# Moving the block sums of the output projection's Strassen–Winograd product from compute engines into accumulating DMAs, with signs rearranged so every sum is an addition

A Trainium2 kernel in Tile, reviewed for correctness before it was run.

## The reference

~~~python
import math
import jax, jax.numpy as jnp
from jax import lax
import numpy as np
D_MODEL = 1024
BATCH = 1
SEQ = 1024
DEPTH = 1
CHUNK = 64
N_MIXERS = 2
EXPAND = 2
D_INNER = EXPAND * D_MODEL
SC_WIDTH = 3
SSD_HEAD_DIM = 64
SSD_HEADS = D_INNER // SSD_HEAD_DIM
SSD_GROUPS = 8
SSD_HPG = SSD_HEADS // SSD_GROUPS
SSD_STATE = 128
SSD_CONV = 4
SSD_XBC = D_INNER + 2 * SSD_GROUPS * SSD_STATE
SSD_IN = D_INNER + SSD_XBC + SSD_HEADS
N_SC_LAYERS = (DEPTH + N_MIXERS - 1) // N_MIXERS
N_SSD_LAYERS = DEPTH // N_MIXERS
EPS = 1e-6
kernel_name = "hybrid_shortconv_ssd_sandwich"
def rms_norm(x, g):
    xf = x.astype(jnp.float32)
    y = xf * lax.rsqrt(jnp.mean(xf * xf, axis=-1, keepdims=True) + EPS)
    return (y * g.astype(jnp.float32)).astype(x.dtype)
def causal_dwconv(u, w):
    width, ch = w.shape
    return lax.conv_general_dilated(
        u, w[:, None, :].astype(u.dtype), window_strides=(1,),
        padding=[(width - 1, 0)], dimension_numbers=("NWC", "WIO", "NWC"),
        feature_group_count=ch)
def short_conv_mixer(u, w_in, conv_w, w_out):
    z, bg, cg, v = jnp.split(u @ w_in.astype(u.dtype), 4, axis=-1)
    y = bg * causal_dwconv(cg * v, conv_w) * jax.nn.silu(z)
    return y @ w_out.astype(u.dtype)
def ssd_chunked(x, dt, a, bm, cm):
    bsz, seqlen = x.shape[0], x.shape[1]
    nc = seqlen // CHUNK
    x = x.astype(jnp.float32).reshape(bsz, nc, CHUNK, SSD_GROUPS, SSD_HPG, SSD_HEAD_DIM)
    dt = dt.reshape(bsz, nc, CHUNK, SSD_GROUPS, SSD_HPG)
    a = a.reshape(SSD_GROUPS, SSD_HPG)
    bm = bm.astype(jnp.float32).reshape(bsz, nc, CHUNK, SSD_GROUPS, SSD_STATE)
    cm = cm.astype(jnp.float32).reshape(bsz, nc, CHUNK, SSD_GROUPS, SSD_STATE)
    a_cum = jnp.cumsum(dt * a, axis=2)
    xdt = x * dt[..., None]
    ac = jnp.moveaxis(a_cum, 2, -1)
    seg = ac[..., :, None] - ac[..., None, :]
    mask = jnp.tril(jnp.ones((CHUNK, CHUNK), dtype=bool))
    decay = jnp.exp(jnp.where(mask, seg, -jnp.inf))
    cb = jnp.einsum("bclgn,bcsgn->bcgls", cm, bm)
    y_diag = jnp.einsum("bcgkls,bcsgkp->bclgkp", cb[:, :, :, None] * decay, xdt)
    decay_states = jnp.exp(a_cum[:, :, -1:] - a_cum)
    states = jnp.einsum("bclgn,bclgk,bclgkp->bcgkpn", bm, decay_states, xdt)
    chunk_decay = jnp.exp(a_cum[:, :, -1])
    def step(h, inp):
        s, d = inp
        return h * d[..., None, None] + s, h
    h0 = jnp.zeros((bsz, SSD_GROUPS, SSD_HPG, SSD_HEAD_DIM, SSD_STATE), jnp.float32)
    _, h_prev = lax.scan(step, h0, (jnp.moveaxis(states, 1, 0), jnp.moveaxis(chunk_decay, 1, 0)))
    h_prev = jnp.moveaxis(h_prev, 0, 1)
    y_off = jnp.einsum("bclgn,bcgkpn,bclgk->bclgkp", cm, h_prev, jnp.exp(a_cum))
    return (y_diag + y_off).reshape(bsz, seqlen, SSD_HEADS, SSD_HEAD_DIM)
def ssd_mixer(u, w_in, conv_w, conv_b, dt_bias, a_log, d_skip, norm_w, w_out):
    bsz, seqlen, _ = u.shape
    proj = u @ w_in.astype(u.dtype)
    z = proj[..., :D_INNER]
    xbc = proj[..., D_INNER:D_INNER + SSD_XBC]
    dt_raw = proj[..., D_INNER + SSD_XBC:]
    xbc = jax.nn.silu(causal_dwconv(xbc, conv_w) + conv_b.astype(u.dtype))
    gn = SSD_GROUPS * SSD_STATE
    xs = xbc[..., :D_INNER]
    bm = xbc[..., D_INNER:D_INNER + gn]
    cm = xbc[..., D_INNER + gn:]
    dt = jax.nn.softplus(dt_raw.astype(jnp.float32) + dt_bias.astype(jnp.float32))
    a = -jnp.exp(a_log.astype(jnp.float32))
    y = ssd_chunked(xs, dt, a, bm, cm)
    y = y + d_skip.astype(jnp.float32)[:, None] * xs.astype(jnp.float32).reshape(
        bsz, seqlen, SSD_HEADS, SSD_HEAD_DIM)
    yg = (y.reshape(bsz, seqlen, D_INNER) * jax.nn.silu(z.astype(jnp.float32)))
    yg = yg.reshape(bsz, seqlen, SSD_GROUPS, D_INNER // SSD_GROUPS)
    yg = yg * lax.rsqrt(jnp.mean(yg * yg, axis=-1, keepdims=True) + EPS)
    yg = yg.reshape(bsz, seqlen, D_INNER) * norm_w.astype(jnp.float32)
    return yg.astype(u.dtype) @ w_out.astype(u.dtype)
def setup_inputs(seed: int = 0) -> dict:
    key = jax.random.key(seed)
    ks = jax.random.split(key, 16)
    f32 = jnp.float32
    x = jax.random.normal(ks[0], (BATCH, SEQ, D_MODEL), f32)
    pre_norm = 1.0 + 0.02 * jax.random.normal(ks[1], (DEPTH, D_MODEL), f32)
    post_norm = 1.0 + 0.02 * jax.random.normal(ks[2], (DEPTH, D_MODEL), f32)
    sc_w_in = jax.random.normal(ks[3], (N_SC_LAYERS, D_MODEL, 4 * D_INNER), f32) * D_MODEL ** -0.5
    sc_conv_w = jax.random.normal(ks[4], (N_SC_LAYERS, SC_WIDTH, D_INNER), f32) * SC_WIDTH ** -0.5
    sc_w_out = jax.random.normal(ks[5], (N_SC_LAYERS, D_INNER, D_MODEL), f32) * D_INNER ** -0.5
    ssd_w_in = jax.random.normal(ks[6], (N_SSD_LAYERS, D_MODEL, SSD_IN), f32) * D_MODEL ** -0.5
    ssd_conv_w = jax.random.normal(ks[7], (N_SSD_LAYERS, SSD_CONV, SSD_XBC), f32) * SSD_CONV ** -0.5
    ssd_conv_b = 0.01 * jax.random.normal(ks[8], (N_SSD_LAYERS, SSD_XBC), f32)
    dt0 = jnp.exp(jax.random.uniform(ks[9], (N_SSD_LAYERS, SSD_HEADS), f32,
                                     math.log(1e-3), math.log(1e-1)))
    ssd_dt_bias = dt0 + jnp.log(-jnp.expm1(-dt0))
    ssd_a_log = jnp.log(jax.random.uniform(ks[10], (N_SSD_LAYERS, SSD_HEADS), f32, 1.0, 16.0))
    ssd_d_skip = 1.0 + 0.1 * jax.random.normal(ks[11], (N_SSD_LAYERS, SSD_HEADS), f32)
    ssd_norm = 1.0 + 0.02 * jax.random.normal(ks[12], (N_SSD_LAYERS, D_INNER), f32)
    ssd_w_out = jax.random.normal(ks[13], (N_SSD_LAYERS, D_INNER, D_MODEL), f32) * D_INNER ** -0.5
    return {"x": x, "pre_norm": pre_norm, "post_norm": post_norm,
            "sc_w_in": sc_w_in, "sc_conv_w": sc_conv_w, "sc_w_out": sc_w_out,
            "ssd_w_in": ssd_w_in, "ssd_conv_w": ssd_conv_w, "ssd_conv_b": ssd_conv_b,
            "ssd_dt_bias": ssd_dt_bias, "ssd_a_log": ssd_a_log, "ssd_d_skip": ssd_d_skip,
            "ssd_norm": ssd_norm, "ssd_w_out": ssd_w_out}
def reference(x, pre_norm, post_norm, sc_w_in, sc_conv_w, sc_w_out, ssd_w_in, ssd_conv_w,
              ssd_conv_b, ssd_dt_bias, ssd_a_log, ssd_d_skip, ssd_norm, ssd_w_out):
    h = x
    for i in range(DEPTH):
        u = rms_norm(h, pre_norm[i])
        j = i // N_MIXERS
        if i % N_MIXERS == 0:
            m = short_conv_mixer(u, sc_w_in[j], sc_conv_w[j], sc_w_out[j])
        else:
            m = ssd_mixer(u, ssd_w_in[j], ssd_conv_w[j], ssd_conv_b[j], ssd_dt_bias[j],
                          ssd_a_log[j], ssd_d_skip[j], ssd_norm[j], ssd_w_out[j])
        h = h + rms_norm(m, post_norm[i])
    return h
_drawn_inputs = setup_inputs
def setup_inputs(seed=0):
    import zlib
    import numpy as np
    out = dict(_drawn_inputs(seed))
    spreads = {}
    factors = {}
    for name, (base, spread) in spreads.items():
        noise = np.random.default_rng([zlib.crc32(name.encode()), seed]).standard_normal(out[name].shape)
        drawn = base * np.exp(spread * noise) if base else spread * noise
        out[name] = __import__('jax').numpy.asarray(drawn.astype(out[name].dtype))
    for name, factor in factors.items():
        out[name] = (out[name] * factor).astype(out[name].dtype)
    return out
~~~

## The kernel before

This version passed the check below.

~~~python
from contextlib import ExitStack
import concourse.bass as bass
import concourse.tile as tile
from concourse import mybir
from concourse.masks import make_identity
from concourse._compat import with_exitstack
F32 = mybir.dt.float32
F32R = mybir.dt.float32r
BF16 = mybir.dt.bfloat16
AF = mybir.ActivationFunctionType
ALU = mybir.AluOpType
EPS = 1e-6
WARM = 14
@with_exitstack
def kernel_body(
    ctx: ExitStack,
    tc: tile.TileContext,
    x: bass.AP,
    pre_norm: bass.AP,
    post_norm: bass.AP,
    w_in: bass.AP,
    conv_w: bass.AP,
    w_out: bass.AP,
    out: bass.AP,
):
    nc = tc.nc
    P = 128
    _, L, D = x.shape
    CI = w_out.shape[1]
    NT = L // P
    NK = D // P
    NC = CI // P
    HB = 512
    NE = D // HB
    TAPS = conv_w.shape[1]
    KH = NK // 2
    TH = NT // 2
    Z, BG, CG, V = 0, 1, 2, 3
    assert L == 2 * HB and D == 2 * HB and NK == NT == 8
    xf = x.rearrange("b l d -> (b l) d")
    of = out.rearrange("b l d -> (b l) d")
    wiv = w_in[0].rearrange("(k p) n -> p k n", p=P)
    wov = w_out[0].rearrange("(c p) n -> p c n", p=P)
    const = ctx.enter_context(tc.tile_pool(name="const", bufs=1))
    small = ctx.enter_context(tc.tile_pool(name="small", bufs=2))
    up = ctx.enter_context(tc.tile_pool(name="up", bufs=7))
    wp = ctx.enter_context(tc.tile_pool(name="wp", bufs=3))
    raw = ctx.enter_context(tc.tile_pool(name="raw", bufs=3))
    psum = ctx.enter_context(tc.tile_pool(name="psum", bufs=8, space=bass.MemoryType.PSUM))
    dram = ctx.enter_context(tc.tile_pool(name="dram", bufs=1, space=bass.MemoryType.DRAM))
    ctx.enter_context(tc.manual_schedule())
    def bank(name):
        return psum.tile([P, HB], F32, tag="bank", name=name)
    def flat(t):
        return t.rearrange("p a b -> p (a b)")
    ident = const.tile([P, P], F32, tag="ident", name="ident")
    eps_t = const.tile([P, 1], F32, tag="eps_t", name="eps_t")
    cw = const.tile([P, TAPS * NC], F32, tag="cw", name="cw")
    CH = NC // 2
    SK = {"c": 0, "e": 1, "f": 2, "d": 3}
    TK = {"d": 0, "e": 1, "g": 2, "c": 3}
    y_d = dram.tile([P, NC, L], F32, tag="y_d", name="y_d")
    s_d = dram.tile([P, 4, CH, HB], F32, tag="s_d", name="s_d")
    t_d = dram.tile([P, 4, CH, HB], F32, tag="t_d", name="t_d")
    def rstd_start(ss, name, n=1):
        sd = small.tile([P, n], F32, tag=f"sd{n}", name=f"sd_{name}")
        nc.scalar.activation(sd, ss, AF.Sqrt, bias=eps_t)
        return sd, ss, name, n
    def rstd_finish(started, more=EPS):
        sd, ss, name, n = started
        def col(tag):
            return small.tile([P, n], F32, tag=f"{tag}{n}", name=f"{tag}_{name}")
        ve, r0, nt, hr, rs = (col(tag) for tag in ("ve", "r0", "nt", "hr", "rs"))
        nc.vector.tensor_scalar(ve, ss, more, None, op0=ALU.add)
        nc.vector.reciprocal(r0, sd)
        nc.vector.tensor_scalar(hr, r0, -0.5, None, op0=ALU.mult)
        if n == 1:
            nc.vector.scalar_tensor_tensor(nt, r0, ve, r0, op0=ALU.mult, op1=ALU.mult)
        else:
            nc.vector.tensor_mul(nt, r0, r0)
            nc.vector.tensor_mul(nt, nt, ve)
        nc.vector.scalar_tensor_tensor(rs, nt, 3.0, hr, op0=ALU.subtract, op1=ALU.mult)
        return rs
    PAIRS = [(c, tys) for c in range(NC) for tys in ((CG, V), (Z, BG))]
    raws, sums, wt = {}, {}, {}
    def fetch(p, rows=(0, 1)):
        if p >= len(PAIRS):
            return
        c, tys = PAIRS[p]
        if p not in raws:
            raws[p] = raw.tile([P, 2, NK, P], F32, tag="raw", name=f"raw_{p}")
        for n in rows:
            c0 = tys[n] * CI + c * P
            nc.sync.dma_start(raws[p][:, n], wiv[:, :, c0 : c0 + P])
    def add_s(p, part):
        if p >= len(PAIRS):
            return
        r = raws[p]
        a11, a12, a21, a22 = (flat(r[:, n, k * KH : (k + 1) * KH]) for n in (0, 1) for k in (0, 1))
        if part == 0:
            sums[p] = raw.tile([P, 4, HB], F32, tag="sum", name=f"sum_{p}", bufs=1)
        s = sums[p]
        if part == 0:
            nc.gpsimd.tensor_add(s[:, 1], a21, a22)
            nc.gpsimd.tensor_sub(s[:, 0], s[:, 1], a11)
        else:
            nc.gpsimd.tensor_sub(s[:, 2], a11, a21)
            nc.gpsimd.tensor_sub(s[:, 3], a12, s[:, 0])
    def split(src, hi, lo):
        nc.scalar.copy(hi, src)
        nc.vector.tensor_sub(lo, src, hi.bitcast(F32))
    def split_w(p, part):
        if p >= len(PAIRS):
            return
        n = 2 * HB if part < 3 else HB
        tag = "w8" if part < 3 else "w4"
        if p == 1 and part == 1:
            t = raw.tile([P, 2, n], F32R, tag="raw", name=f"w{part}_{p}")
        else:
            t = wp.tile([P, 2, n], F32R, tag=tag, name=f"w{part}_{p}", bufs=3 if part < 3 else 2)
        if part == 0:
            src = flat(raws[p][:, 0])
        elif part == 3:
            src = flat(raws[p][:, 1, KH:])
        else:
            src = flat(sums[p][:, 2 * (part - 1) : 2 * part])
        split(src, t[:, 0], t[:, 1])
        wt[p, part] = t
    WHERE = {"a": (0, 0), "b": (0, HB), "c": (1, 0), "e": (1, HB), "d": (2, 0), "f": (2, HB), "g": (3, 0)}
    ORDER = "abcedfg"
    UH, UL = {}, {}
    def new_u(i):
        u = up.tile([P, 2, KH, HB], F32R, tag="u", name=f"u_{i}")
        UH[i], UL[i] = u[:, 0], u[:, 1]
    for i in ORDER[:-1]:
        new_u(i)
    banks = {}
    def product(p, i, ks=None):
        part, off = WHERE[i]
        w = wt[p, part]
        which = {"b": "y", "e": "v", "f": "v"}.get(i, "x")
        first = i in "abe"
        if first and (p, which) not in banks:
            banks[p, which] = bank(f"p{which}_{p}")
        ps = banks[p, which]
        for k in range(KH) if ks is None else ks:
            hi = w[:, 0, off + k * P : off + (k + 1) * P]
            lo = w[:, 1, off + k * P : off + (k + 1) * P]
            last = k == KH - 1
            nc.tensor.matmul(ps, lo, UH[i][:, k], start=first and k == 0, stop=False, skip_group_check=True)
            nc.tensor.matmul(ps, hi, UL[i][:, k], start=False, stop=False, skip_group_check=True)
            nc.tensor.matmul(ps, hi, UH[i][:, k], start=False, stop=last, skip_group_check=True)
    sn, cvs = {}, {}
    def snap(p, i):
        t = snp.tile([P, HB], F32, tag="sn", name=f"sn{i}_{p}", bufs=5)
        nc.scalar.copy(t, banks[p, "v" if i == "e" else "x"])
        sn[p, i] = t
    def tap(c, j):
        i = j * NC + c
        return cw[:, i : i + 1]
    def after(p, i):
        c = p // 2
        x_, v_ = banks[p, "x"], banks.get((p, "v"))
        if i in "ace":
            snap(p, i)
        if i == "b":
            t = sn[p, "a"]
            nc.vector.tensor_add(t, banks[p, "y"], t)
        elif i == "c" and p % 2:
            nc.scalar.activation(sn[p, "a"], sn[p, "a"], AF.Silu)
        elif i == "d":
            t = sn[p, "e"]
            nc.vector.tensor_add(t, x_, t)
            if p % 2:
                nc.gpsimd.tensor_mul(t, t, cvs[c][:, HB:])
        elif i == "f":
            t = sn[p, "c"]
            nc.vector.tensor_add(t, v_, t)
            if p % 2:
                nc.scalar.activation(t, t, AF.Silu)
                nc.gpsimd.tensor_mul(cvs[c][:, HB:], t, sn[p, "e"])
            else:
                nc.gpsimd.tensor_mul(gpad[:, TAPS - 1 + HB :], t, sn[p, "e"])
        elif i == "g":
            if p % 2:
                cv = cvs[c][:, :HB]
                nc.vector.tensor_mul(cv, x_, cv)
                nc.vector.tensor_mul(cv, cv, sn[p, "a"])
                y_done(c, cvs.pop(c))
            else:
                nc.vector.tensor_mul(gpad[:, TAPS - 1 : TAPS - 1 + HB], x_, sn[p, "a"])
                conv(c)
    done = {}
    def y_done(c, cv):
        nc.sync.dma_start(y_d[:, c], cv)
        done[c] = cv
    def fetch_s(c):
        if c >= CH:
            done[c] = done[c], raw.tile([P, 4, HB], F32, tag="raw", name=f"s_{c}")
            nc.sync.dma_start(flat(done[c][1][:, :2]), y_d[:, c - CH])
    def add_y(c):
        if c < CH:
            cv = done.pop(c)
            t = tmp.tile([P, HB], F32, tag="s3", name=f"s3_{c}")
            nc.vector.tensor_sub(t, cv[:, :HB], cv[:, HB:])
            nc.sync.dma_start(s_d[:, SK["d"], c], t)
        else:
            cv, t = done.pop(c)
            nc.vector.tensor_add(t[:, 1], t[:, 1], cv[:, HB:])
            nc.vector.tensor_sub(t[:, 0], t[:, 1], t[:, 0])
            nc.vector.tensor_sub(t[:, 2], cv[:, :HB], t[:, 0])
            nc.sync.dma_start(s_d[:, :3, c - CH], t[:, :3])
    ts = {}
    def fetch_t(j):
        ts[j] = raw.tile([P, 4, HB], F32, tag="raw", name=f"t_{j}")
        nc.sync.dma_start(ts[j].rearrange("p (k e) d -> p k (e d)", k=2), wov[:, j :: CH])
    def add_t(j, eng):
        t = ts.pop(j)
        eng.tensor_sub(t[:, 1], t[:, 1], t[:, 0])
        eng.tensor_sub(t[:, 3], t[:, 3], t[:, 1])
        eng.tensor_sub(t[:, 0], t[:, 3], t[:, 0])
        eng.tensor_sub(t[:, 2], t[:, 2], t[:, 3])
        nc.sync.dma_start(t_d[:, :, j], t)
    idle = small.tile([P, P], F32, tag="idle", name="idle", bufs=1)
    nc.vector.memset(idle, 0.0)
    nc.gpsimd.memset(eps_t, EPS)
    make_identity(nc, ident)
    mixed = ExitStack()
    snp = mixed.enter_context(tc.tile_pool(name="snp", bufs=1, reuse_waits="tile"))
    head = ExitStack()
    hp = head.enter_context(tc.tile_pool(name="head", bufs=1, reuse_waits="tile"))
    xa = hp.tile([P, TH, D], F32, tag="xa", name="xa")
    bt = flat(xa).rearrange("p (q k l) -> p q k l", q=2, k=KH)
    xb = up.tile([P, TH, D], F32, tag="u", name="xb")
    xs = [xa[:, t] for t in range(TH)] + [xb[:, t] for t in range(TH)]
    rows = wp.tile([P, 2 + TH, P], F32, tag="w4", name="rows", bufs=2)
    grow, cw_rows = rows[:NK, 0], rows[: TAPS * NC, 1]
    junk = wp.tile([P, D], F32, tag="w4", name="junk", bufs=2)
    sq = small.tile([P, NT], F32, tag="sq", name="sq", bufs=1)
    gcol = small.tile([P, NK], F32, tag="gcol", name="gcol", bufs=1)
    dg = rows[:, 2:]
    def load_x(t):
        nc.sync.dma_start(xs[t], xf[t * P : (t + 1) * P, :])
    nc.scalar.dma_start(grow, pre_norm.rearrange("a (k p) -> (a k) p", p=P))
    for t in range(TH):
        load_x(t)
    raws[0] = raw.tile([P, 2, NK, P], F32, tag="raw", name="raw_0")
    warm = small.tile([P, 1], F32, tag="sd1", name="warm")
    nc.scalar.activation(warm, eps_t, AF.Sqrt)
    pw = bank("pw")
    def stir(n):
        for _ in range(n):
            nc.tensor.matmul(pw[:, :P], idle, idle, start=True, stop=True, skip_group_check=True)
    def square(t):
        out = flat(raws[0][:, 0]) if t == 0 else junk
        nc.scalar.activation(out, xs[t], AF.Square, scale=D ** -0.5, accum_out=sq[:, t : t + 1])
    def square_v(t):
        nc.vector.scalar_tensor_tensor(
            flat(UL["e"][:, :2]), xs[t], 1.0 / D, xs[t], op0=ALU.mult, op1=ALU.mult, accum_out=sq[:, t : t + 1]
        )
    def pre_rstd(ts):
        return rstd_finish(rstd_start(sq[:, ts[0] : ts[-1] + 1], f"pre{ts[0]}", len(ts)))
    pk = {}
    def turn(k, t):
        if (k, t // TH) not in pk:
            pk[k, t // TH] = bank(f"pk_{k}_{t // TH}")
        dst = pk[k, t // TH][:, t % TH * P : (t % TH + 1) * P]
        src = xs[t][:, k * P : (k + 1) * P]
        if t < TH:
            nc.tensor.matmul(dst, src, dg[:, t], start=True, stop=True, skip_group_check=True)
        else:
            nc.tensor.transpose(dst, src, ident)
    def col(k):
        return xb[:, :, k * P : (k + 1) * P]
    def by_tile(a):
        return a.rearrange("p (t l) -> p t l", t=TH)
    def high(i, kk, src, k):
        nc.scalar.activation(UH[i][:, kk], src, AF.Copy, scale=gcol[:, k : k + 1])
    def low(i, kk, src, k):
        nc.vector.scalar_tensor_tensor(
            UL[i][:, kk], src, gcol[:, k : k + 1], UH[i][:, kk].bitcast(F32), op0=ALU.mult, op1=ALU.subtract
        )
    plain_w = {}
    def high_plain(p, n):
        plain_w[p, n] = wp.tile([P, 2, D], F32R, tag="w8", name=f"wn{n}_{p}", bufs=3)
        nc.scalar.copy(plain_w[p, n][:, 0], flat(raws[p][:, n]))
    def low_plain(p, n):
        t = plain_w[p, n]
        nc.vector.tensor_sub(t[:, 1], flat(raws[p][:, n]), t[:, 0].bitcast(F32))
    def plain(p, n, half, part, kks=range(4), first=None, last=None):
        i = "abef"[2 * half + part]
        if (p, n, half) not in banks:
            banks[p, n, half] = bank(f"pp_{p}_{n}_{half}")
        ps, w = banks[p, n, half], plain_w[p, n]
        first = part == 0 if first is None else first
        last = part == 1 if last is None else last
        for j, kk in enumerate(kks):
            k = part * KH + kk
            hi, lo = (w[:, h, k * P : (k + 1) * P] for h in (0, 1))
            end = last and j == len(kks) - 1
            nc.tensor.matmul(ps, hi, UH[i][:, kk], start=first and j == 0, stop=False, skip_group_check=True)
            nc.tensor.matmul(ps, lo, UH[i][:, kk], start=False, stop=False, skip_group_check=True)
            nc.tensor.matmul(ps, hi, UL[i][:, kk], start=False, stop=end, skip_group_check=True)
    def plain_snap(p, n):
        t = snp.tile([P, HB], F32, tag="sn", name=f"sp{n}_{p}", bufs=5)
        nc.scalar.copy(t, banks[p, n, 0])
        sn[p, n] = t
    def plain_add(p, n):
        nc.vector.tensor_add(sn[p, n], banks[p, n, 1], sn[p, n])
    def rebuild(q, js=range(4)):
        for j in js:
            ks = slice(j, j + 1)
            i = "ab"[q]
            nc.gpsimd.tensor_add(bt[:, q, ks], UH[i][:, ks].bitcast(F32), UL[i][:, ks].bitcast(F32))
    stir(WARM)
    for t in range(TH):
        square(t)
        if t == 0:
            fetch(0)
            for t2 in range(TH, NT):
                load_x(t2)
            fetch(1)
            nc.sync.dma_start(cw_rows, conv_w[0].rearrange("t (c p) -> (t c) p", p=P))
            fetch(2)
        rs = pre_rstd([t])
        nc.vector.tensor_scalar(dg[:, t], ident, rs, None, op0=ALU.mult)
        for k in range(NK - 1 if t < 2 else KH):
            turn(k, t)
        if t == 0:
            pg = pw[:, P : P + NK]
            nc.tensor.transpose(pg, grow, ident[:NK, :NK])
        if t == 1:
            nc.vector.tensor_copy(gcol, pg)
            stir(2)
    high_plain(0, 0)
    low_plain(0, 0)
    def read_k(k):
        i, kk = "ab"[k // KH], k % KH
        high(i, kk, pk[k, 0], k)
        low(i, kk, pk[k, 0], k)
    for k in range(KH):
        read_k(k)
    high_plain(0, 1)
    low_plain(0, 1)
    for k in range(KH):
        plain(0, 0, 0, 0, [k], first=k == 0)
        for t in (2, 3) if k < KH - 1 else range(TH):
            turn(k + KH, t)
    read_k(4)
    square(TH)
    square_v(TH + 1)
    plain_snap(0, 0)
    plain(0, 1, 0, 0)
    for k in (5, 6, 7):
        read_k(k)
    plain_snap(0, 1)
    plain(0, 0, 0, 1)
    plain(0, 1, 0, 1)
    rebuild(0, [0, 1])
    square_v(TH + 3)
    split_w(1, 0)
    square(TH + 2)
    rs2 = pre_rstd(list(range(TH, NT)))
    for j in range(TH):
        x2 = xs[TH + j]
        if j % 2:
            nc.vector.tensor_scalar(x2, x2, rs2[:, j : j + 1], None, op0=ALU.mult)
        else:
            nc.scalar.activation(x2, x2, AF.Copy, scale=rs2[:, j : j + 1])
    hold = small.tile([P, 1], F32, tag="hold", name="hold", bufs=1)
    nc.gpsimd.tensor_copy(hold, xs[NT - 1][:, :1])
    add_s(1, 0)
    rebuild(0, [2, 3])
    add_s(1, 1)
    rebuild(1)
    pc = bank("pcw")
    nc.tensor.transpose(pc[:, : TAPS * NC], cw_rows, ident[: TAPS * NC, : TAPS * NC])
    nc.scalar.copy(cw, pc[:, : TAPS * NC])
    def turn2(kk):
        for k in (kk + KH, kk):
            for t in range(TH, NT):
                turn(k, t)
    def second(kk):
        t1, t2 = col(kk), col(kk + KH)
        p12, p22 = pk[kk, 1], pk[kk + KH, 1]
        g1, g2 = gcol[:, kk : kk + 1], gcol[:, kk + KH : kk + KH + 1]
        nc.vector.scalar_tensor_tensor(t1, by_tile(p12), g1, by_tile(bt[:, 0, kk]), op0=ALU.mult, op1=ALU.subtract)
        high("f", kk, p22, kk + KH)
        nc.vector.scalar_tensor_tensor(t2, by_tile(p22), g2, t1, op0=ALU.mult, op1=ALU.subtract)
        nc.scalar.copy(by_tile(UH["e"][:, kk]), t1)
        low("f", kk, p22, kk + KH)
        nc.vector.tensor_sub(by_tile(UL["e"][:, kk]), t1, by_tile(UH["e"][:, kk]).bitcast(F32))
    def plain_late(kk, part):
        for n in (0, 1):
            plain(0, n, 1, part, [kk], first=part == 1 and kk == 0, last=part == 0 and kk == KH - 1)
    product(1, "b", (0, 1))
    turn2(0)
    second(0)
    product(1, "b", (2, 3))
    sn[1, "a"] = snp.tile([P, HB], F32, tag="sn", name="sna_1", bufs=5)
    nc.scalar.copy(sn[1, "a"], banks[1, "y"])
    product(1, "a", (0, 1))
    turn2(1)
    second(1)
    product(1, "a", (2, 3))
    plain_late(0, 1)
    turn2(2)
    second(2)
    nc.vector.tensor_add(sn[1, "a"], banks[1, "x"], sn[1, "a"])
    split_w(1, 3)
    plain_late(0, 0)
    plain_late(1, 1)
    turn2(3)
    second(3)
    split_w(1, 1)
    plain_late(1, 0)
    for kk in (2, 3):
        for part in (1, 0):
            plain_late(kk, part)
    def cols4(q, j):
        ks = slice((q * KH + 2 * j) * P, (q * KH + 2 * j + 2) * P)
        return xb[:, :, ks].rearrange("p t (k l) -> p k t l", k=2)
    def halves(a, j):
        return a[:, 2 * j : 2 * j + 2].rearrange("p k (t l) -> p k t l", t=TH)
    def t_halves(i, src):
        hi, lo = ((lambda j, u=u: halves(u[i], j)) for u in (UH, UL))
        return (
            lambda j: nc.scalar.copy(hi(j), src(j)),
            lambda j: nc.vector.tensor_sub(lo(j), src(j), hi(j).bitcast(F32)),
        )
    def t_split(i, src):
        hi, lo = t_halves(i, src)
        for j in range(2):
            hi(j)
            lo(j)
    def t_sub(q):
        for j in range(2):
            b, t2 = halves(bt[:, q], j), cols4(1, j)
            if q == 0:
                nc.vector.tensor_sub(b, t2, b)
            else:
                nc.vector.tensor_sub(b, b, t2)
    t_split("c", lambda j: cols4(1, j))
    t_sub(0)
    split_w(1, 2)
    t_split("d", lambda j: halves(bt[:, 0], j))
    product(1, "c")
    snap(1, "c")
    t_sub(1)
    new_u("g")
    product(1, "e")
    snap(1, "e")
    product(1, "d")
    g_hi, g_lo = t_halves("g", lambda j: halves(bt[:, 1], j))
    g_hi(0)
    g_lo(0)
    g_hi(1)
    nc.vector.tensor_add(sn[1, "e"], banks[1, "x"], sn[1, "e"])
    g_lo(1)
    product(1, "f")
    product(1, "g")
    split_w(2, 0)
    plain_add(0, 0)
    plain_add(0, 1)
    nc.vector.tensor_add(sn[1, "c"], banks[1, "v"], sn[1, "c"])
    head.close()
    tmp = mixed.enter_context(tc.tile_pool(name="tmp", bufs=1, reuse_waits="tile"))
    gpad = tmp.tile([P, TAPS - 1 + L], F32, tag="gpad", name="gpad")
    nc.gpsimd.memset(gpad[:, : TAPS - 1], 0.0)
    add_s(2, 0)
    add_s(2, 1)
    fetch(3)
    def conv(c):
        cv = tmp.tile([P, L], F32, tag="cv", name=f"cv_{c}", bufs=2)
        nc.scalar.activation(cv, gpad[:, :L], AF.Copy, scale=tap(c, 0))
        for j in range(1, TAPS):
            nc.vector.scalar_tensor_tensor(
                cv, gpad[:, j : j + L], tap(c, j), cv, op0=ALU.mult, op1=ALU.add
            )
        cvs[c] = cv
    def first_chunk(i):
        if i == "":
            g = gpad[:, TAPS - 1 : TAPS - 1 + HB]
            nc.scalar.copy(g, banks[0, 0, 0])
            nc.vector.tensor_mul(g, banks[0, 1, 0], g)
            nc.vector.tensor_mul(gpad[:, TAPS - 1 + HB :], sn[0, 0], sn[0, 1])
            split_w(2, 1)
            conv(0)
            nc.gpsimd.tensor_mul(cvs[0][:, HB:], cvs[0][:, HB:], sn[1, "e"])
        elif i == "a":
            split_w(2, 2)
        elif i == "b":
            cv = cvs[0]
            nc.scalar.activation(sn[1, "c"], sn[1, "c"], AF.Silu)
            nc.scalar.activation(sn[1, "a"], sn[1, "a"], AF.Silu)
            nc.gpsimd.tensor_mul(cv[:, HB:], cv[:, HB:], sn[1, "c"])
            split_w(2, 3)
        elif i == "c":
            cv = cvs.pop(0)
            nc.vector.tensor_mul(cv[:, :HB], banks[1, "x"], cv[:, :HB])
            nc.vector.tensor_mul(cv[:, :HB], sn[1, "a"], cv[:, :HB])
            y_done(0, cv)
    OUT = [(i, h) for i in ORDER for h in (0, 1)]
    UNITS = [(side, i, h) for i, h in OUT for side in "uy"]
    CQ = CH // 2
    fetched, OP = [], {}
    def fetch_unit():
        n = len(fetched)
        if n >= len(UNITS):
            return
        side, i, h = UNITS[n]
        js = slice(h * CQ, (h + 1) * CQ)
        far = slice(CH + h * CQ, CH + (h + 1) * CQ)
        if side == "u":
            plain_u = {"a": wov[:, js, :HB], "b": wov[:, far, :HB], "f": wov[:, far, HB:]}
            src = plain_u[i] if i in plain_u else t_d[:, TK[i], js]
        else:
            plain_y = {"a": y_d[:, js, :HB], "b": y_d[:, far, :HB], "g": y_d[:, far, HB:]}
            src = plain_y[i] if i in plain_y else s_d[:, SK[i], js]
        tag, bufs = ("sum", 1) if n % 4 == 3 else ("raw", 3)
        r = raw.tile([P, CQ, HB], F32, tag=tag, name=f"r{side}_{i}{h}", bufs=bufs)
        nc.sync.dma_start(r, src)
        fetched.append(r)
    def split_unit():
        n = len(OP)
        if n >= len(UNITS):
            return
        side, i, h = UNITS[n]
        t = up.tile([P, 2, CQ, HB], F32R, tag="u", name=f"o{side}_{i}{h}")
        for q in (slice(0, CQ // 2), slice(CQ // 2, CQ)):
            split(flat(fetched[n][:, q]), flat(t[:, 0, q]), flat(t[:, 1, q]))
        OP[side, i, h] = t
    END = len(PAIRS) - 1
    TODO = {p: p // 2 - 2 for p in range(4, 4 + 2 * CH - 2, 2)}
    TODO[2 * CH + 1] = CH - 1
    first_chunk("")
    for p in range(2, len(PAIRS)):
        q, prev = p + 1, p // 2 - 1
        for i in ORDER:
            product(p, i)
            after(p, i)
            if p == 2:
                first_chunk(i)
            if i == "a" and p < END:
                add_s(q, 0)
                if p in TODO:
                    fetch_t(TODO[p])
                if p % 2 == 0 and p > 2:
                    fetch_s(prev)
                if p + 2 <= END:
                    fetch(p + 2)
            if p == END - 1 and i in "cd":
                fetch_unit()
            if p == END:
                if i in "abcdg":
                    split_unit()
                    fetch_unit()
            elif i == "b":
                split_w(q, 0)
                add_s(q, 1)
                if p in TODO:
                    add_t(TODO[p], nc.gpsimd if p % 2 else nc.vector)
                if p == 3 or p % 2 == 0 and p > 2:
                    add_y(prev)
            elif i == "e":
                split_w(q, 1)
            elif i == "f":
                split_w(q, 2)
            elif i == "g":
                split_w(q, 3)
    fetch_s(NC - 1)
    add_y(NC - 1)
    mixed.close()
    p2 = ctx.enter_context(tc.tile_pool(name="p2", bufs=1, reuse_waits="tile"))
    fetch_unit()
    gpost = wp.tile([P, D], F32, tag="w4", name="gpost", bufs=2)
    nc.sync.dma_start(gpost, post_norm.broadcast_to([P, D]))
    xr = wp.tile([P, 2, D], F32, tag="w8", name="xr", bufs=3)
    gx = wp.tile([P, TH, HB], F32, tag="w8", name="gx", bufs=3)
    acc = p2.tile([P, 3, TH, HB], F32, tag="acc", name="acc")
    jk = p2.tile([P, HB], BF16, tag="jk", name="jk")
    so = small.tile([P, NT, NE], F32, tag="so", name="so", bufs=1)
    C11, C12, C22 = (acc[:, j] for j in range(3))
    ob = {}
    def out_mm(i, h, q):
        which = i if i == "b" else "v" if i in "ef" else "x"
        if (which, q) not in ob:
            ob[which, q] = bank(f"po_{which}{q}")
        ps, u, y = ob[which, q], OP["u", i, h], OP["y", i, h]
        for k in range(CQ):
            hi, lo = (y[:, z, k, q * P : (q + 1) * P] for z in (0, 1))
            first, last = i in "abe" and h == 0 and k == 0, h == 1 and k == CQ - 1
            nc.tensor.matmul(ps, lo, u[:, 0, k], start=first, stop=False, skip_group_check=True)
            nc.tensor.matmul(ps, hi, u[:, 1, k], start=False, stop=False, skip_group_check=True)
            nc.tensor.matmul(ps, hi, u[:, 0, k], start=False, stop=last, skip_group_check=True)
    def halves_of(t):
        q = t % TH
        return (C11[:, q], C12[:, q]) if t < TH else (ob["x", q], C22[:, q])
    def norm_square(t, e):
        nc.scalar.activation(jk, halves_of(t)[e], AF.Square, scale=D ** -0.5, accum_out=so[:, t, e : e + 1])
    def load_res(t):
        nc.sync.dma_start(xr[:, t % 2], xf[t * P : (t + 1) * P, :])
    def store(t, e, src):
        nc.sync.dma_start(of[t * P : (t + 1) * P, e * HB : (e + 1) * HB], src)
    sums_of = {}
    def early_half(t):
        e = 0 if t < TH else 1
        norm_square(t, e)
        o = halves_of(t)[e]
        nc.vector.tensor_mul(o, o, gpost[:, e * HB : (e + 1) * HB])
        sums_of[t] = small.tile([P, 1], F32, tag="ss", name=f"ss_{t}", bufs=NT)
        nc.vector.tensor_scalar(sums_of[t], so[:, t, e : e + 1], EPS, None, op0=ALU.add)
    def finish(t):
        early = 0 if t < TH else 1
        late = 1 - early
        o, r = halves_of(t), xr[:, t % 2].rearrange("p (e d) -> p e d", e=NE)
        gl = gpost[:, late * HB : (late + 1) * HB]
        ss, sl = sums_of[t], so[:, t, late : late + 1]
        sd = small.tile([P, 1], F32, tag="sd1", name=f"sd_post{t}")
        nc.scalar.activation(sd, sl, AF.Sqrt, bias=ss)
        if t < TH:
            rs = rstd_finish((sd, sl, f"post{t}", 1), ss)
            z = o[late]
            nc.vector.scalar_tensor_tensor(z, z, rs, gl, op0=ALU.mult, op1=ALU.mult)
            nc.gpsimd.tensor_add(z, z, r[:, late])
        else:
            z = gx[:, t - TH]
            nc.vector.tensor_mul(z, o[late], gl)
            rs = rstd_finish((sd, sl, f"post{t}", 1), ss)
            nc.vector.scalar_tensor_tensor(z, z, rs, r[:, late], op0=ALU.mult, op1=ALU.add)
            store(t, late, z)
        nc.vector.scalar_tensor_tensor(o[early], o[early], rs, r[:, early], op0=ALU.mult, op1=ALU.add)
        store(t, early, o[early])
        if t < TH:
            store(t, late, z)
    def combine(i, q):
        x_, v_ = ob["x", q], ob.get(("v", q))
        if i == "a":
            nc.scalar.copy(C11[:, q], x_)
        elif i == "b":
            nc.vector.tensor_add(C11[:, q], ob["b", q], C11[:, q])
            early_half(q)
        elif i == "c":
            nc.scalar.copy(C12[:, q], x_)
        elif i == "e":
            nc.scalar.copy(C22[:, q], v_)
        elif i == "d":
            nc.vector.tensor_add(C22[:, q], x_, C22[:, q])
            early_half(q + TH)
        elif i == "f":
            nc.vector.tensor_add(C12[:, q], v_, C12[:, q])
            norm_square(q, 1)
        else:
            norm_square(q + TH, 0)
    def finish_row(t):
        finish(t)
        if t + 2 < NT:
            load_res(t + 2)
    for n, (i, h) in enumerate(OUT[:-2]):
        if (i, h) == ("f", 0):
            load_res(0)
            load_res(1)
        for q in range(TH):
            out_mm(i, h, q)
        for _ in "uy":
            split_unit()
            fetch_unit()
        if h == 1:
            for q in range(TH):
                combine(i, q)
                if i == "f" and q > 0:
                    finish_row(q - 1)
    finish_row(TH - 1)
    assert len(OP) == len(UNITS)
    for q in range(TH):
        for h in (0, 1):
            out_mm("g", h, q)
        combine("g", q)
        finish_row(q + TH)
_INS = ["x", "pre_norm", "post_norm", "sc_w_in", "sc_conv_w", "sc_w_out"]
def kernel(**inputs):
    import numpy as np
    import concourse.bacc as bacc
    from concourse.bass_utils import run_bass_kernel_spmd
    nc = bacc.Bacc("TRN2", target_bir_lowering=False, num_devices=1)
    arrays, args = {}, []
    for name in _INS:
        a = np.ascontiguousarray(inputs[name])
        arrays[f"in_{name}"] = a
        args.append(
            nc.dram_tensor(f"in_{name}", a.shape, mybir.dt.from_np(a.dtype), kind="ExternalInput").ap()
        )
    shape = arrays["in_x"].shape
    args.append(nc.dram_tensor("out_0", shape, F32, kind="ExternalOutput").ap())
    with tile.TileContext(nc) as tc:
        kernel_body(tc, *args)
    r = run_bass_kernel_spmd(nc, [arrays], core_ids=[0])
    return r.results[0]["out_0"]
~~~

## The change

The change forms the left and right operand sums of the second fast matrix product in DRAM, using GpSimd-issued DMAs with `accum_op=ALU.add`, so Vector, GpSimd arithmetic and the SBUF staging tiles for `s_` and `t_` are no longer needed. Since a DMA can add but not subtract here, the convolution taps of the upper half of the channels are negated and the right operand of product `c` is negated when it is split. Two output quadrants then come out negative, and the final residual step subtracts them or multiplies by -1.

~~~diff
--- before.py
+++ after.py
@@ -189,39 +189,39 @@
                 y_done(c, cvs.pop(c))
             else:
                 nc.vector.tensor_mul(gpad[:, TAPS - 1 : TAPS - 1 + HB], x_, sn[p, "a"])
                 conv(c)
-    done = {}
+    def more(dst, src):
+        nc.gpsimd.dma_start(dst, src, accum_op=ALU.add)
     def y_done(c, cv):
-        nc.sync.dma_start(y_d[:, c], cv)
-        done[c] = cv
-    def fetch_s(c):
+        lo, hi = cv[:, :HB], cv[:, HB:]
+        j = c % CH
+        if c < CH:
+            nc.sync.dma_start(s_d[:, SK["d"], j], lo)
+            nc.sync.dma_start(s_d[:, SK["c"], j], lo)
+            nc.sync.dma_start(s_d[:, SK["e"], j], hi)
+            nc.sync.dma_start(y_d[:, c, :HB], lo)
+            more(s_d[:, SK["d"], j], hi)
+        else:
+            nc.sync.dma_start(s_d[:, SK["f"], j], lo)
+            nc.sync.dma_start(y_d[:, c], cv)
+            more(s_d[:, SK["e"], j], hi)
+    def add_y(c):
         if c >= CH:
-            done[c] = done[c], raw.tile([P, 4, HB], F32, tag="raw", name=f"s_{c}")
-            nc.sync.dma_start(flat(done[c][1][:, :2]), y_d[:, c - CH])
-    def add_y(c):
-        if c < CH:
-            cv = done.pop(c)
-            t = tmp.tile([P, HB], F32, tag="s3", name=f"s3_{c}")
-            nc.vector.tensor_sub(t, cv[:, :HB], cv[:, HB:])
-            nc.sync.dma_start(s_d[:, SK["d"], c], t)
-        else:
-            cv, t = done.pop(c)
-            nc.vector.tensor_add(t[:, 1], t[:, 1], cv[:, HB:])
-            nc.vector.tensor_sub(t[:, 0], t[:, 1], t[:, 0])
-            nc.vector.tensor_sub(t[:, 2], cv[:, :HB], t[:, 0])
-            nc.sync.dma_start(s_d[:, :3, c - CH], t[:, :3])
-    ts = {}
+            j = c - CH
+            more(s_d[:, SK["c"], j], s_d[:, SK["e"], j])
+            more(s_d[:, SK["f"], j], s_d[:, SK["c"], j])
     def fetch_t(j):
-        ts[j] = raw.tile([P, 4, HB], F32, tag="raw", name=f"t_{j}")
-        nc.sync.dma_start(ts[j].rearrange("p (k e) d -> p k (e d)", k=2), wov[:, j :: CH])
-    def add_t(j, eng):
-        t = ts.pop(j)
-        eng.tensor_sub(t[:, 1], t[:, 1], t[:, 0])
-        eng.tensor_sub(t[:, 3], t[:, 3], t[:, 1])
-        eng.tensor_sub(t[:, 0], t[:, 3], t[:, 0])
-        eng.tensor_sub(t[:, 2], t[:, 2], t[:, 3])
-        nc.sync.dma_start(t_d[:, :, j], t)
+        for i, k, e in (("e", 0, 0), ("d", 0, 1), ("c", 1, 1), ("g", 1, 0)):
+            nc.sync.dma_start(t_d[:, TK[i], j], wov[:, k * CH + j, e * HB : (e + 1) * HB])
+    def add_t(j, step):
+        if step == 0:
+            more(t_d[:, TK["e"], j], wov[:, j, HB:])
+            more(t_d[:, TK["d"], j], wov[:, CH + j, HB:])
+        elif step == 1:
+            more(t_d[:, TK["c"], j], t_d[:, TK["e"], j])
+        else:
+            more(t_d[:, TK["g"], j], t_d[:, TK["c"], j])
     idle = small.tile([P, P], F32, tag="idle", name="idle", bufs=1)
     nc.vector.memset(idle, 0.0)
     nc.gpsimd.memset(eps_t, EPS)
     make_identity(nc, ident)
@@ -374,9 +374,11 @@
     add_s(1, 1)
     rebuild(1)
     pc = bank("pcw")
     nc.tensor.transpose(pc[:, : TAPS * NC], cw_rows, ident[: TAPS * NC, : TAPS * NC])
-    nc.scalar.copy(cw, pc[:, : TAPS * NC])
+    half = lambda a, h: a.rearrange("p (j c) -> p j c", j=TAPS)[:, :, h * CH : (h + 1) * CH]
+    nc.scalar.copy(half(cw, 0), half(pc[:, : TAPS * NC], 0))
+    nc.scalar.mul(half(cw, 1), half(pc[:, : TAPS * NC], 1), -1.0)
     def turn2(kk):
         for k in (kk + KH, kk):
             for t in range(TH, NT):
                 turn(k, t)
@@ -527,9 +529,14 @@
             return
         side, i, h = UNITS[n]
         t = up.tile([P, 2, CQ, HB], F32R, tag="u", name=f"o{side}_{i}{h}")
         for q in (slice(0, CQ // 2), slice(CQ // 2, CQ)):
-            split(flat(fetched[n][:, q]), flat(t[:, 0, q]), flat(t[:, 1, q]))
+            src, hi, lo = flat(fetched[n][:, q]), flat(t[:, 0, q]), flat(t[:, 1, q])
+            if (side, i) == ("u", "c"):
+                nc.scalar.mul(hi, src, -1.0)
+                nc.vector.scalar_tensor_tensor(lo, src, -1.0, hi.bitcast(F32), op0=ALU.mult, op1=ALU.subtract)
+            else:
+                split(src, hi, lo)
         OP[side, i, h] = t
     END = len(PAIRS) - 1
     TODO = {p: p // 2 - 2 for p in range(4, 4 + 2 * CH - 2, 2)}
     TODO[2 * CH + 1] = CH - 1
@@ -544,10 +551,8 @@
             if i == "a" and p < END:
                 add_s(q, 0)
                 if p in TODO:
                     fetch_t(TODO[p])
-                if p % 2 == 0 and p > 2:
-                    fetch_s(prev)
                 if p + 2 <= END:
                     fetch(p + 2)
             if p == END - 1 and i in "cd":
                 fetch_unit()
@@ -557,19 +562,20 @@
                     fetch_unit()
             elif i == "b":
                 split_w(q, 0)
                 add_s(q, 1)
-                if p in TODO:
-                    add_t(TODO[p], nc.gpsimd if p % 2 else nc.vector)
-                if p == 3 or p % 2 == 0 and p > 2:
+                if p % 2 == 0 and p > 2:
                     add_y(prev)
             elif i == "e":
                 split_w(q, 1)
             elif i == "f":
                 split_w(q, 2)
+            if p in TODO and i in "edf":
+                add_t(TODO[p], "edf".index(i))
+            if p == END or i in "bef":
+                pass
             elif i == "g":
                 split_w(q, 3)
-    fetch_s(NC - 1)
     add_y(NC - 1)
     mixed.close()
     p2 = ctx.enter_context(tc.tile_pool(name="p2", bufs=1, reuse_waits="tile"))
     fetch_unit()
@@ -621,12 +627,12 @@
         if t < TH:
             rs = rstd_finish((sd, sl, f"post{t}", 1), ss)
             z = o[late]
             nc.vector.scalar_tensor_tensor(z, z, rs, gl, op0=ALU.mult, op1=ALU.mult)
-            nc.gpsimd.tensor_add(z, z, r[:, late])
+            nc.gpsimd.tensor_sub(z, r[:, late], z)
         else:
             z = gx[:, t - TH]
-            nc.vector.tensor_mul(z, o[late], gl)
+            nc.vector.scalar_tensor_tensor(z, o[late], -1.0, gl, op0=ALU.mult, op1=ALU.mult)
             rs = rstd_finish((sd, sl, f"post{t}", 1), ss)
             nc.vector.scalar_tensor_tensor(z, z, rs, r[:, late], op0=ALU.mult, op1=ALU.add)
             store(t, late, z)
         nc.vector.scalar_tensor_tensor(o[early], o[early], rs, r[:, early], op0=ALU.mult, op1=ALU.add)
@@ -637,9 +643,9 @@
         x_, v_ = ob["x", q], ob.get(("v", q))
         if i == "a":
             nc.scalar.copy(C11[:, q], x_)
         elif i == "b":
-            nc.vector.tensor_add(C11[:, q], ob["b", q], C11[:, q])
+            nc.vector.tensor_sub(C11[:, q], C11[:, q], ob["b", q])
             early_half(q)
         elif i == "c":
             nc.scalar.copy(C12[:, q], x_)
         elif i == "e":
~~~

## The check

The check is the build for the chip, then a run in the instruction-level simulator with its race detector on. The run must end, and the outputs must be finite and agree with the reference within bounds. The ways it can end:

A. it passes
B. a data race: two accesses to the same memory (SBUF, PSUM or DRAM) that nothing orders, a PSUM bank conflict among them
C. a semaphore race: a wait that different increments can meet, or an increment or clear that is not ordered with a wait and can change what the wait sees
D. deadlock or hang: instructions wait on each other for ever, whether the build finds the cycle, the simulator stops, or the run times out
E. NaN or inf turns up in an output or on the way
F. wrong values: finite, but they differ from the reference by more than the check allows
G. a read of memory that was never written or still holds another tile's data, or an access out of bounds
H. the build refuses the kernel: no space, an operand or instruction that the hardware rules do not allow, or a check of the builder such as low-precision accumulation
I. the chip stops the program with an error

## The review, before the run

**Signs, the largest risk.** `half(cw, 1)` selects channels 8 to 15 of every tap, since `tap` uses column `j * NC + c`. Everything after `conv` is linear in `cv`, so the stored blocks are A11, A21, -A12 and -A22.

The DRAM sums become:
- d = A11+A21
- e = A21-A22
- c = A11+A21-A22
- f = A11+A21-A12-A22

The right sums become:
- e = B11+B12
- d = B12+B22
- c = B11+B12+B22
- g = B11+B12+B21+B22

Product `c` is negated in `split_unit`; its low part is `-src - hi`, which matches the negated high part.

Expanding by bank:
- `x` after a and c is -A11B12 - A11B22 - A21(B11+B12+B22) + A22(B11+B12+B22).
- Adding d leaves -A21B11 + A22(B11+B12+B22). Adding e then gives C22 = A21B12 + A22B22, positive.
- U2+e+f collapses to -(A11B12 + A12B22), so C12 is negative.
- `x` after g is -(A21B11 + A22B21), so C21 is negative.
- b is -A12B21, and `tensor_sub(C11[:, q], C11[:, q], ob["b", q])` gives a positive C11.

`finish` treats exactly the two late halves as negative: `tensor_sub(z, r[:, late], z)` for the top rows and the -1.0 multiplier for the bottom rows. The early halves stay positive, and the squared sums ignore sign. All four quadrants agree with the reference.

**DRAM coverage.** For c<8, `y_d[:, c, HB:]` is no longer written. The plain reads are a (near, low half), b (far, low half) and g (far, high half), so nothing reads the gap. All four `s_d` planes and all four `t_d` planes get a plain write for j=0..7 before any accumulate. `TODO` maps 4,6,…,16 to 0..6 and 17 to 7. `add_y` does work for c=8..14 at p=18..30, and for c=15 after the loop.

**Order of accumulates.** `ORDER` is "abcedfg", so `"edf".index(i)` gives steps 0, 1, 2 in program order. Each target has one plain writer and one accumulate. `more(s_d[:, SK["f"], j], s_d[:, SK["c"], j])` reads what the preceding GpSimd DMA wrote. The Trainium skill's DMA page says sharing a queue does not order two DMAs, so a completion wait is needed. These are DRAM tiles, and Tile tracks the write-after-write and read-after-write dependencies. The previous version already relied on that for `y_d` followed by `fetch_s`, both on sync.

**`cv` reuse.** Two slots. For c of 1 or more, `conv(c+2)` comes three pairs after `y_done(c)`. The added sync and GpSimd DMAs are recorded readers, so the slot waits for them. `cv[:, HB:]` is written by GpSimd and then read by a GpSimd-issued DMA; that too needs a tracked wait.

**Slots and deadlock.** `raw` loses the `s_` and `t_` tiles, so pressure falls. At `fetch(p + 2)` only raw_{p+1} must stay live in the steady state. The unit fetches keep their order, and the single `sum` slot is released, by `split_w` for its first unit and by `split_unit` for the later ones, before it is needed. GpSimd may stall on DMA completions, but each such wait is on earlier work, so no cycle forms. SBUF use drops by the `s3` tile.

**Legality.** The same skill page restricts accumulating DMAs to GpSimd, which `more` uses. Operands are fp32 on both sides with 512-element rows, under the 2048-element limit for inline accumulation. New Vector operations take at most one PSUM input. `gpsimd.tensor_sub` has only SBUF operands. The split still writes F32R from both engines. The three-dimensional `half` views match in shape.

**Numerics.** Each sum has at most four terms, as before, in fp32 with the same high/low split.

**Least trusted place.** The back-to-back DRAM-to-DRAM accumulates in `add_y` and `add_t`: they depend on the builder accepting this DMA form and on completion waits between GpSimd DMAs, neither of which the earlier version exercised.

Chances: A 82%, B 5%, C 2%, D 3%, E 1%, F 3%, G 1%, H 3%, I 0%.

Forecast: A

## The result

The version passed the check. It also gave the right result on a Trainium2 chip.

## Which parts matter

Each of these was run through the same check:

- the change without its part at lines 378 to 378 (from `nc.scalar.copy(cw, pc[:, : TAPS * NC])`) of the kernel before: gave wrong values ("output 0 (1, 1024, 1024): relative error 9.845e-01 (under 2e-2 is asked for); farthest at (0, 884, 312): 4.351983547210693 for -3.1479504108428955")

## Why

**Signs: the one part tested by leaving it out.** The accumulating DMAs here use `accum_op=ALU.add`, so the minus signs are moved elsewhere. `nc.scalar.mul(half(cw, 1), half(pc[:, : TAPS * NC], 1), -1.0)` negates all taps of channel blocks 8 to 15. What follows `conv` up to the stored blocks is linear in `cv`: the SiLU acts on `z`, never on `cv`. The stored blocks are therefore A11, A21, -A12 and -A22.

With the right operand of product `c` negated in `split_unit`, the banks give C22 positive, C12 and C21 negative, and -A12B21 in the `b` bank, which belongs to C11. Three lines restore the result:
- `nc.vector.tensor_sub(C11[:, q], C11[:, q], ob["b", q])`
- `nc.gpsimd.tensor_sub(z, r[:, late], z)` for C12
- `nc.vector.scalar_tensor_tensor(z, o[late], -1.0, gl, op0=ALU.mult, op1=ALU.mult)` for C21

The row norms use squares and ignore the sign.

With the old `nc.scalar.copy(cw, pc[:, : TAPS * NC])` kept and the rest changed, the check reported wrong values. Replacing A12 and A22 by their negatives in the expansion explains it. Every quadrant then gives the near-channel part minus the far-channel part, for example A21B11 - A22B21 in place of A21B11 + A22B21. The farthest element, (0, 884, 312), lies in the C21 quadrant. If both parts have equal size and are unrelated, the relative error after the norm and the residual comes to about 1, close to the reported 9.845e-01. The tap negation and the later sign changes therefore stand or fall together.

**Chained sums in DRAM.** `more(s_d[:, SK["c"], j], s_d[:, SK["e"], j])` must see e after the stored -A22 was added, and `more(s_d[:, SK["f"], j], s_d[:, SK["c"], j])` must see the finished c. In code order this holds. For c of 1 or more, `y_done(c)` runs at p = 2c+1, step `g`; `add_y(c)` runs at p = 2c+2, step `b`; the last one, for c = 15, stands after the loop. On the right side, `"edf".index(i)` follows `ORDER = "abcedfg"`, so steps 0, 1 and 2 are issued in that order, after `fetch_t` at step `a`.

Code order alone does not make one DMA see another's bytes. `s_d` and `t_d` are tiles, so the read and write dependencies are tracked and turned into waits; the race detector found nothing unordered. Swapping the two lines in `add_y` would keep the accesses ordered and still leave f without the A21 and A22 terms (not run).

**First reads of the sums.** Two units are fetched at p = 30, five at p = 31 and one after `add_y(NC - 1)`. These are the eight units of products a and b, all read from plain `wov` or `y_d`. The first unit of c comes later, so no sum plane is read before its last accumulate has been issued.

**Memory left unwritten.** `y_d[:, c, HB:]` is no longer written for c < 8. The plain readers are a (near, `:HB`), b (far, `:HB`) and g (far, `HB:`), so none touches the gap. Each accumulated plane first gets a plain write. For `t_d`, `TODO` covers j = 0 to 6 at p = 4 to 16, and j = 7 at p = 17.

**Buffer reuse.** `cv` has two slots. `conv(c+2)` is issued three pairs after `y_done(c)` (two for c = 0, whose `y_done` runs at p = 2), and the DMAs reading `cv` are recorded readers of that slot.

**Not settled.** Only the tap negation was left out in a run. The other sign changes, and the waits between accumulates, are supported by the pass and by the reading above. No timing is given, so whether the change gains speed is open.

## On a chip

A simulator pass leaves open whether each accumulate on the chip really starts after the earlier write of the same bytes has landed; the Trainium skill's page "DMA: Bandwidth & Descriptors" says that a shared queue does not order two DMAs and that a write landing inside another's accumulate is lost. Here the chip run gave the right result, which supports the waits for the timings of that run.

## The review in hindsight

The forecast was right. The deciding step was the full expansion of all four quadrants from the negated blocks, ending in "C12 is negative" and "-(A21B11 + A22B21)", matched against the two late halves in `finish`. The run with the tap negation left out confirms that this sign bookkeeping is what the values hang on. The DRAM coverage check, which named the unread gap in `y_d`, closed the uninitialised-read question.

One step was thinner. The ordering of accumulates was closed with "Tile tracks the write-after-write and read-after-write dependencies", by analogy with a plain store followed by a plain load in the earlier version. An accumulate also reads its destination, and that earlier version had no such DMA, as the review itself says under the least trusted place. The review also did not count when the first sum plane is fetched. Counting the `fetch_unit` calls, eight of them up to the one after the loop, shows that all eight belong to products a and b.

## What to carry to other kernels

When a change moves minus signs so that sums become pure additions, expand every output block from the stored signs to the last line and check that the norm or other later steps ignore or undo them. A producer's sign and its consumers' signs are one change: with the tap negation alone left out, this kernel gave a relative error near 1. When sums move into accumulating DMAs, check that each target gets a plain write first, that chained sums are issued in dependency order, and that a completion wait, not the queue, separates each of these DMAs, the plain write included, from the next one on the same bytes.
